# A change to a kernel

A Trainium2 kernel in Tile. Each change is traced through the code before it is run; then its result is given, and at the end why.

## The inputs

From the reference program:

~~~python
D_MODEL = 2048
BATCH = 1
SEQ = 1024
DEPTH = 1
DEC_BATCH = 8
DEC_SEQ = 16
PAST_LEN = 1024
CHUNK = 64
Q_BLOCK = 128
D_MIX = D_MODEL
D_POOL = D_MIX // 2
POOL_WINDOWS = (2, 4, 8, 16)
N_POOL_GROUPS = len(POOL_WINDOWS)
POOL_GROUP = D_POOL // N_POOL_GROUPS
POOL_HIST = max(POOL_WINDOWS) - 1
N_HEADS = 8
D_NOPE = 128
D_ROPE = 64
D_V = 128
D_MLA = N_HEADS * D_V
Q_RANK = D_MODEL // 4
KV_RANK = D_MODEL // 8
D_PLE = 256
ROPE_THETA = 10000.0
EPS = 1e-6
ATTN_SCALE = (D_NOPE + D_ROPE) ** -0.5
NEG_INF = -1e30
D_IN = 2 * D_POOL + Q_RANK + KV_RANK + D_ROPE + D_MLA
SPLIT_IDX = (D_POOL, 2 * D_POOL, 2 * D_POOL + Q_RANK, 2 * D_POOL + Q_RANK + KV_RANK,
             2 * D_POOL + Q_RANK + KV_RANK + D_ROPE)
kernel_name = 'hymba_pool_mla_streaming_step'
_drawn_inputs = setup_inputs
def setup_inputs(seed: int = 0) -> dict:
    key = jax.random.key(seed)
    ks = jax.random.split(key, 32)
    f32 = jnp.float32
    def nrm(k, shape, scale=1.0):
        return jax.random.normal(k, shape, f32) * scale
    def gain(k, n):
        return 1.0 + 0.1 * jax.random.normal(k, (DEPTH, n), f32)
    return {
        'x_prompt': nrm(ks[0], (BATCH, SEQ, D_MODEL)),
        'x_sample': nrm(ks[1], (DEC_BATCH, DEC_SEQ, D_MODEL)),
        'cache_ckv': nrm(ks[2], (DEPTH, DEC_BATCH, PAST_LEN, KV_RANK)),
        'cache_krope': nrm(ks[3], (DEPTH, DEC_BATCH, PAST_LEN, D_ROPE)),
        'state_pool': nrm(ks[4], (DEPTH, DEC_BATCH, POOL_HIST, D_POOL)),
        'p_prompt': nrm(ks[5], (DEPTH, BATCH, SEQ, D_PLE)),
        'p_sample': nrm(ks[6], (DEPTH, DEC_BATCH, DEC_SEQ, D_PLE)),
        'norm_g': gain(ks[7], D_MODEL),
        'w_in': nrm(ks[8], (DEPTH, D_MODEL, D_IN), D_MODEL ** -0.5),
        'q_norm_g': gain(ks[9], Q_RANK),
        'w_uq': nrm(ks[10], (DEPTH, Q_RANK, N_HEADS * (D_NOPE + D_ROPE)), Q_RANK ** -0.5),
        'kv_norm_g': gain(ks[11], KV_RANK),
        'w_ukv': nrm(ks[12], (DEPTH, KV_RANK, N_HEADS * (D_NOPE + D_V)), KV_RANK ** -0.5),
        'q_nope_g': gain(ks[13], D_NOPE),
        'q_rope_g': gain(ks[14], D_ROPE),
        'k_nope_g': gain(ks[15], D_NOPE),
        'k_rope_g': gain(ks[16], D_ROPE),
        'w_pool': nrm(ks[17], (DEPTH, N_POOL_GROUPS, POOL_GROUP, POOL_GROUP), POOL_GROUP ** -0.5),
        'pool_scale': gain(ks[18], D_POOL),
        'w_out': nrm(ks[19], (DEPTH, D_MIX, D_MODEL), D_MIX ** -0.5),
        'ple_norm_g': gain(ks[20], D_MODEL),
        'w_ple_gate': nrm(ks[21], (DEPTH, D_MODEL, D_MODEL), D_MODEL ** -0.5),
        'b_ple_gate': nrm(ks[22], (DEPTH, D_MODEL), 0.01),
        'w_ple': nrm(ks[23], (DEPTH, D_PLE, D_MODEL), D_PLE ** -0.5),
    }
def setup_inputs(seed=0):
    import zlib
    import numpy as np
    out = dict(_drawn_inputs(seed))
    spreads = {}
    factors = {'cache_ckv': 3.057,
     'cache_krope': 5.722,
     'q_norm_g': 8.0,
     'q_nope_g': 8.0,
     'q_rope_g': 8.0,
     'k_nope_g': 8.0,
     'ple_norm_g': 3.262,
     'b_ple_gate': 53.412}
    for name, (base, spread) in spreads.items():
        noise = np.random.default_rng([zlib.crc32(name.encode()), seed]).standard_normal(out[name].shape)
        drawn = base * np.exp(spread * noise) if base else spread * noise
        out[name] = __import__('jax').numpy.asarray(drawn.astype(out[name].dtype))
    for name, factor in factors.items():
        out[name] = (out[name] * factor).astype(out[name].dtype)
    return out
~~~

## The kernel

This version passes the check below. Parts that the changes do not touch are left out, as marked.

~~~python
from contextlib import ExitStack
import concourse.bass as bass
from concourse import mybir
F32 = mybir.dt.float32
F32R = mybir.dt.float32r
I32 = mybir.dt.int32
AF = mybir.ActivationFunctionType
ALU = mybir.AluOpType
AX = mybir.AxisListType
PSUM = bass.MemoryType.PSUM
DRAM = bass.MemoryType.DRAM
D = 2048
SEQ = 1024
NB = 8
NS = 16
NTOK = SEQ + NB * NS
P = 128
KT = D // P
TB = 384
NT = NTOK // TB
HIST = 15
H = 8
DN = 128
DR = 64
QR = 512
KVR = 256
EPS = 1e-6
SCALE = (DN + DR) ** -0.5
NEG = -1e30
RSQRT_SEED = 1597463007.0
WKC = 4
GAINS = (("norm_g", KT), ("ple_norm_g", KT), ("q_norm_g", 4), ("kv_norm_g", 2), ("b_ple_gate", KT), ("pool_scale", 8),
         ("q_nope_g", 1), ("k_nope_g", 1))
class K:
    def __init__(self, tc, io):
        self.tc, self.nc, self.io = tc, tc.nc, io
        self.n = 0
        self.queue = []
    def later(self, gen):
        if next(gen, self) is not self:
            self.queue.append(gen)
    def tick(self):
        self.queue = [g for g in self.queue if next(g, self) is not self]
    def name(self, s):
        self.n += 1
        return f"{s}_{self.n}"
    def t(self, pool, shape, tag, dt=F32, **kw):
        return pool.tile(shape, dt, tag=tag, name=self.name(tag), **kw)
    def split(self, hi, lo, src, scale=None, eng=None):
        nc = self.nc
        eng = eng or nc.vector
        if scale is None:
            nc.scalar.activation(hi, src, AF.Copy)
            eng.tensor_tensor(lo, src, hi, ALU.subtract)
        else:
            nc.scalar.activation(hi, src, AF.Copy, scale=scale)
            eng.scalar_tensor_tensor(lo, src, scale, hi, ALU.mult, ALU.subtract)
    def mm3(self, out, sh, sl, mh, ml, start, stop):
        mm = self.nc.tensor.matmul
        mm(out, sh, mh, start=start, stop=False)
        mm(out, sl, mh, start=False, stop=False)
        self.last = mm(out, sh, ml, start=False, stop=stop)
    def rsqrt(self, pool, y, v, tag):
        ve = self.nc.vector
        shape = list(y.shape)
        a = self.t(pool, shape, tag + "a")
        ve.tensor_scalar(y.bitcast(I32), v.bitcast(I32), -0.5, RSQRT_SEED, ALU.mult, ALU.add)
        for _ in range(3):
            ve.tensor_tensor(a[:], y, y, ALU.mult)
            ve.scalar_tensor_tensor(a[:], a[:], -0.5, v, ALU.mult, ALU.mult)
            ve.scalar_tensor_tensor(y, a[:], 1.5, y, ALU.add, ALU.mult)
    def spread(self, pool, ps, out, r):
        nc = self.nc
        n = r.shape[1]
        rb = self.t(pool, [P, n, P], "sq")
        nc.vector.tensor_copy(rb[:], r[:].unsqueeze(2).to_broadcast([P, n, P]))
        for j in range(n):
            nc.tensor.transpose(ps[:, j * P:(j + 1) * P], rb[:, j, :], self.ident[:])
        nc.scalar.activation(out[:], ps[:, :n * P], AF.Copy)
def load_w(k, wp, src, chunks=range(KT // WKC), scales=None, bufs=5):
    nc = k.nc
    out = {}
    for c in chunks:
        raw = k.t(wp, [P, WKC, P], "wraw", bufs=3)
        nc.sync.dma_start(raw[:], src[:, c * WKC:(c + 1) * WKC, :])
        hi = k.t(wp, [P, WKC, P], "wh", F32R, bufs=bufs)
        lo = k.t(wp, [P, WKC, P], "wl", F32R, bufs=bufs)
        if scales is None:
            k.split(hi[:], lo[:], raw[:])
        else:
            for j in range(WKC):
                kt = c * WKC + j
                k.split(hi[:, j, :], lo[:, j, :], raw[:, j, :], scales[:, kt:kt + 1])
        out[c] = (hi, lo)
    return out
def project(k, ps, w, xh, xl, kts=range(KT)):
    for i, kt in enumerate(kts):
        hi, lo = w[kt // WKC]
        j = kt % WKC
        k.mm3(ps, hi[:, j, :], lo[:, j, :], xh[:, i, :], xl[:, i, :], i == 0, i == len(kts) - 1)
def phase1(k, sc):
    tc, nc, io = k.tc, k.nc, k.io
    es, left = ExitStack(), ExitStack()
    ap = [left.enter_context(tc.tile_pool(name="p1a", bufs=1, reuse_waits="tile")),
          es.enter_context(tc.tile_pool(name="p1b", bufs=1, side="right", reuse_waits="tile"))]
    wp = es.enter_context(tc.tile_pool(name="p1w", bufs=1, side="right", reuse_waits="tile"))
    rp = es.enter_context(tc.tile_pool(name="p1r", bufs=1, side="right", reuse_waits="tile"))
    mp = es.enter_context(tc.tile_pool(name="p1m", bufs=1, space=PSUM, reuse_waits="tile"))
    xh, xl = zip(*[[k.t(ap[t > 0], [P, KT, TB], f"A{t}{x}", F32R) for x in "hl"] for t in range(NT)])
    R = [k.t(rp, [P, TB], f"R{t}") for t in range(NT)]
    def mm_bank():
        return k.t(mp, [P, 512], "mm", bufs=4)
    def aux_bank():
        return k.t(mp, [P, 512], "aux", bufs=2)
    cts = [("ckv", 20), ("ckv", 21), ("kr", 0)] + [("cq", 16 + i) for i in range(4)]
    cts += [("gp", 8 + i) for i in range(8)] + [("u", i) for i in range(8)]
    def weights(kind, ct):
        if kind != "kr":
            return load_w(k, wp, io["w_in"][ct])
        out = []
        for c in range(KT // WKC):
            raw = k.t(wp, [P, WKC, DR], "wraw", bufs=3)
            nc.sync.dma_start(raw[:], io["w_kr"][:, c * WKC:(c + 1) * WKC, :])
            hl = k.t(wp, [P, WKC, P], "wh", F32R, bufs=5)
            k.split(hl[:, :, :DR], hl[:, :, DR:], raw[:])
            out.append(hl)
        return out
    k.ones = k.t(k.cp, [P, P], "ones")
    nc.vector.memset(k.ones[:], 1.0)
    nc.scalar.activation(k.ones[:], k.ones[:], AF.Copy)
    w0 = {}
    with tc.tile_pool(name="p1x", bufs=1, side="right", reuse_waits="tile") as xp:
        for t in range(NT):
            for a, b in ([(0, 1), (1, 2)] if t == 0 else [(0, 2)]) + [(j, j + 2) for j in range(2, KT, 2)]:
                raw = k.t(xp, [P, 2, TB], "xraw", bufs=8)
                nc.sync.dma_start(raw[:, :b - a, :], io["xT"][t][:, a:b, :])
                if t == 0 and a % WKC == 0:
                    w0.update(load_w(k, wp, io["w_in"][cts[0][1]], [a // WKC]))
                if t == 0 and a == 0:
                    consts(k)
                for i in range(a, b):
                    k.split(xh[t][:, i, :], xl[t][:, i, :], raw[:, i - a, :], k.norm_g[:, i:i + 1])
    nc.sync.dma_start(k.ident[:], io["ident"])
    stats = [(k.t(rp, [P, 3, 4], f"part{t}"), k.t(rp, [P, 3], f"ssq{t}"), k.t(rp, [P, 3], f"inv{t}")) for t in range(NT)]
    def row_factor(xp, t, j):
        part, v, r = stats[t]
        for i in range(4):
            raw = k.t(xp, [P, D // 4], "xnat", bufs=3)
            nc.scalar.dma_start(raw[:], io["xN"][3 * t + j][:, i * D // 4:(i + 1) * D // 4])
            nc.scalar.activation(raw[:], raw[:], AF.Square, accum_out=part[:, j, i:i + 1])
        if j == 2:
            nc.vector.tensor_reduce(v[:], part[:], AX.X, ALU.add)
            nc.vector.tensor_scalar(v[:], v[:], 1.0 / D, EPS, ALU.mult, ALU.add)
            k.rsqrt(xp, r[:], v[:], "rs")
            yield
            yield
            yield
            k.spread(xp, aux_bank(), R[t], r)
    def latent_factor(lp, kind, t, acc):
        yield
        yield
        a = aux_bank()
        for j in range(3):
            nc.tensor.matmul(a[:, j:j + 1], acc[:, j * P:(j + 1) * P], k.ones[:, :1], start=True, stop=True)
        r = stats[t][2]
        v = k.t(lp, [P, 3], "lv")
        s = k.t(lp, [P, 3], "ls")
        nc.vector.tensor_tensor(v[:], r[:], r[:], ALU.mult)
        nc.vector.scalar_tensor_tensor(v[:], a[:, :3], 1.0 / (KVR if kind == "ckv" else QR), v[:], ALU.mult, ALU.mult)
        nc.vector.tensor_scalar_add(v[:], v[:], EPS)
        k.rsqrt(lp, s[:], v[:], "lrs")
        nc.vector.tensor_tensor(s[:], s[:], r[:], ALU.mult)
        yield
        yield
        out = k.t(lp, [P, TB], "srow")
        k.spread(lp, aux_bank(), out, s)
        nc.sync.dma_start(sc["s_" + kind][t][:], out[:])
    def gated(pool, kind, n, t, w):
        ps = mm_bank()
        project(k, ps[:, :TB], w, xh[t], xl[t])
        k.tick()
        ev = k.t(pool, [P, TB], "ev", bufs=3)
        nc.vector.tensor_tensor(ev[:], ps[:, :TB], R[t][:], ALU.mult)
        nc.scalar.activation(ev[:], ev[:], AF.Silu)
        nc.sync.dma_start(sc[kind][t][:, n, :], ev[:])
    with tc.tile_pool(name="p1c", bufs=1, side="right", reuse_waits="tile") as lp:
        kc = k.t(lp, [P, 9, DR], "kc")
        ks = k.t(lp, [P, 9, DR], "ks")
        rope_tables(k, lp, kc, ks, io["k_rope_g2"], 1.0)
        acc = {}
        for i, (kind, ct) in enumerate(cts[:7]):
            w, wn = (w0 if i == 0 else wn), weights(*cts[i + 1])
            for t in range(NT):
                ps = mm_bank()
                if kind == "kr":
                    for kt in range(KT):
                        st = w[kt // WKC][:, kt % WKC, :]
                        nc.tensor.matmul(ps[:, :TB], st, xh[t][:, kt, :], start=kt == 0, stop=False)
                        nc.tensor.matmul(ps[:, :TB], st, xl[t][:, kt, :], start=False, stop=kt == KT - 1)
                    k.tick()
                    k.later(rope_key(k, lp, aux_bank, ps, R[t], kc, ks, t, sc))
                    continue
                project(k, ps[:, :TB], w, xh[t], xl[t])
                k.tick()
                for j in range(6 * i + 2 * t, min(6 * i + 2 * t + 2, 9)):
                    k.later(row_factor(lp, *divmod(j, 3)))
                first = ct in (20, 16)
                last = ct in (21, 19)
                n = ct - (20 if kind == "ckv" else 16)
                ev = k.t(lp, [P, TB], "ev", bufs=3)
                nc.scalar.activation(ev[:], ps[:, :TB], AF.Copy)
                nc.sync.dma_start(sc[kind][t][:, n, :], ev[:])
                if first:
                    acc[t] = k.t(lp, [P, TB], f"acc{t}")
                    nc.vector.tensor_tensor(acc[t][:], ev[:], ev[:], ALU.mult)
                else:
                    sq = k.t(lp, [P, TB], "sq")
                    nc.vector.tensor_tensor(sq[:], ev[:], ev[:], ALU.mult)
                    nc.vector.tensor_tensor(acc[t][:], acc[t][:], sq[:], ALU.add)
                if last:
                    k.later(latent_factor(lp, kind, t, acc[t]))
        for i in range(2):
            w, wn = wn, weights(*cts[8 + i])
            for t in range(NT):
                gated(lp, "gp", i, t, w)
    with tc.tile_pool(name="p1p", bufs=1, side="right", reuse_waits="tile") as pp:
        inv = k.t(pp, [P, 16], "inv")
        nc.sync.dma_start(inv[:], io["inv_cnt"])
        pool = Pool(k, pp, aux_bank, inv, sc)
        late = None
        for i, (kind, ct) in enumerate(cts[9:]):
            w, wn = wn, weights(*(cts[10 + i] if 10 + i < len(cts) else ("gm", 22)))
            for t in range(NT):
# ... lines 234 to 238 left out
                if late:
                    pool.mix(*late)
                    late = None
                if ct % 2 == 0 and t == 0:
                    pool.weights(ct // 2)
                pool.tile(ct, t, ps, R[t])
                late = (ct // 2, t) if ct % 2 else None
        w, wn = wn, weights("gm", 23)
        for t in range(NT):
            gated(pp, "gm", 0, t, w)
            if t == 0:
                pool.mix(*late)
    gp = es.enter_context(tc.tile_pool(name="p1g", bufs=1, side="right", reuse_waits="tile"))
    for i in range(1, 8):
        w, wn = wn, weights("gm", 23 + i) if i < 7 else None
        for t in range(NT):
            gated(gp, "gm", i, t, w)
            if i == 7 and t == 0:
                left.close()
                yield
    es.close()
    yield
def rope_tables(k, pool, tcos, tsin, gain2, scale):
    nc, io = k.nc, k.io
    g = k.t(pool, [P, 2, DR], "ropeg")
    nc.sync.dma_start(g[:], gain2.partition_broadcast(P))
    nc.sync.dma_start(tcos[:], io["rope_cos"])
    nc.sync.dma_start(tsin[:], io["rope_sin"])
    for tab, i in ((tcos, 0), (tsin, 1)):
        gb = g[:, i:i + 1, :].to_broadcast([P, 9, DR])
        nc.vector.scalar_tensor_tensor(tab[:], tab[:], float(scale), gb, ALU.mult, ALU.mult)
def rotate(k, out, xn, tmp, c, s, eng):
    h = DR // 2
    eng.tensor_tensor(tmp[..., :h], xn[..., h:], s[..., :h], ALU.mult)
    eng.tensor_tensor(tmp[..., h:], xn[..., :h], s[..., h:], ALU.mult)
    eng.tensor_tensor(xn, xn, c, ALU.mult)
    eng.tensor_tensor(out, xn, tmp, ALU.add)
def rope_key(k, lp, aux_bank, ps, R, kc, ks, t, sc):
    nc = k.nc
    x = k.t(lp, [P, TB], "ev", bufs=3)
    nc.vector.tensor_tensor(x[:], ps[:, :TB], R[:], ALU.mult)
    yield
    a = aux_bank()
    av = a[:, :TB].rearrange("p (j c) -> p j c", j=3)
    for j in range(3):
        nc.tensor.transpose(av[:, j, :], x[:, j * P:(j + 1) * P], k.ident[:])
    hl = k.t(lp, [P, 3, P], "krhl")
    nc.scalar.activation(hl[:], av, AF.Copy)
    kr = k.t(lp, [P, 3, DR], "kr")
    nc.vector.tensor_tensor(kr[:], hl[:, :, :DR], hl[:, :, DR:], ALU.add)
    tmp = k.t(lp, [P, 3, DR], "krt")
    nc.vector.tensor_tensor(tmp[:], kr[:], kr[:], ALU.mult)
    v = k.t(lp, [P, 3], "krv")
    r = k.t(lp, [P, 3], "krr")
    nc.vector.tensor_reduce(v[:], tmp[:], AX.X, ALU.add)
    nc.vector.tensor_scalar(v[:], v[:], 1.0 / DR, EPS, ALU.mult, ALU.add)
    k.rsqrt(lp, r[:], v[:], "krs")
    nc.vector.tensor_tensor(kr[:], kr[:], r[:].unsqueeze(2).to_broadcast([P, 3, DR]), ALU.mult)
    o = k.t(lp, [P, 3, 2, DR], "kro")
    sl = slice(3 * t, 3 * t + 3)
    rotate(k, o[:, :, 0, :], kr[:], tmp[:], kc[:, sl, :], ks[:, sl, :], nc.vector)
    nc.vector.tensor_copy(o[:, :, 1, :], o[:, :, 0, :])
    nc.sync.dma_start(k.io["krope"][:, sl, :], o[:, :, 0, :])
    yield
    yield
    b = aux_bank()
    for j in range(3):
        nc.tensor.transpose(b[:, j * P:(j + 1) * P], o[:, j, :, :].rearrange("p a c -> p (a c)"), k.ident[:])
    e = k.t(lp, [P, TB], "ev", bufs=3)
    nc.scalar.activation(e[:], b[:, :TB], AF.Copy)
    nc.sync.dma_start(sc["krT2"][t][:], e[:])
class Pool:
    def __init__(self, k, pp, aux_bank, inv, sc):
        self.k, self.pp, self.aux, self.inv, self.sc = k, pp, aux_bank, inv, sc
        self.d = {}
        self.prev = None
    def weights(self, g):
        k, pp = self.k, self.pp
        raw = k.t(pp, [P, 2, 256], "pwraw")
        k.nc.sync.dma_start(raw[:], k.io["w_pool"][g])
        self.wh = k.t(pp, [P, 2, 256], "pwh", F32R)
        self.wl = k.t(pp, [P, 2, 256], "pwl", F32R)
        k.split(self.wh[:], self.wl[:], raw[:])
    def window(self, u, n, out, w, lead=()):
        k, pp, nc = self.k, self.pp, self.k.nc
        L = n + HIST
        shape = [P] + list(lead) + [L]
        cur = u
        step = 1
        i = 0
        while step < w:
            nxt = k.t(pp, shape, f"s{i % 2}")
            a = 2 * step - 1
            nc.gpsimd.tensor_tensor(nxt[..., a:L], cur[..., a:L], cur[..., a - step:L - step], ALU.add)
            cur = nxt
            step *= 2
# ... lines 335 to 337 left out
    def tile(self, ct, t, ps, R):
        k, pp, nc, io, sc = self.k, self.pp, self.k.nc, self.k.io, self.sc
# ... lines 340 to 345 left out
        if t == 0:
            nc.gpsimd.memset(u[:, :HIST], 0.0)
        else:
            nc.gpsimd.tensor_copy(u[:, :HIST], self.prev[:, TB:TB + HIST])
        self.prev = u
        nc.vector.tensor_tensor(u[:, HIST:], ps[:, :n], R[:, :n], ALU.mult)
# ... lines 352 to 365 left out
    def mix(self, g, t):
        k, pp, nc, sc = self.k, self.pp, self.k.nc, self.sc
# ... lines 368 to 373 left out
        for o in range(2):
            n = 2 * g + o
            gate = k.t(pp, [P, TB], "ev", bufs=3)
            nc.sync.dma_start(gate[:], sc["gp"][t][:, n, :])
            ps = self.aux()
            sl = slice(o * P, (o + 1) * P)
            for c in range(2):
# ... lines 381 to 383 left out
def consts(k):
    nc, io, cp = k.nc, k.io, k.cp
    n = io["gains"].shape[1]
    g = k.t(cp, [P, n], "gains")
    nc.sync.dma_start(g[:], io["gains"])
    o = 0
    for nm, w in GAINS:
        setattr(k, nm, g[:, o:o + w])
        o += w
    k.ident = k.t(cp, [P, P], "ident")
class Embed:
    def __init__(self, k, es, sc, banks, bufs=2):
        self.k, self.sc, self.banks, self.bufs = k, sc, banks, bufs
        self.at = None
        self.pl = es.enter_context(k.tc.tile_pool(name="p5a", bufs=1, side="right", reuse_waits="tile"))
        self.pp = es.enter_context(k.tc.tile_pool(name="p5p", bufs=1, space=PSUM, reuse_waits="tile"))
    def block(self, t, cts=range(KT), bank=None):
        k, nc, io, pl = self.k, self.k.nc, self.k.io, self.pl
# ... lines 402 to 421 left out
class Shared:
    def __init__(self, k):
        self.left = ExitStack()
        pl = self.left.enter_context(k.tc.tile_pool(name="mid", bufs=1, reuse_waits="tile"))
        self.wkh = k.t(pl, [P, 2, H * DN], "wkh", F32R)
        self.wkl = k.t(pl, [P, 2, H * DN], "wkl", F32R)
    def late(self, k, es):
        pr = es.enter_context(k.tc.tile_pool(name="midr", bufs=1, side="right", reuse_waits="tile"))
        NQ = H * NS
        self.qp = k.t(pr, [P, 2, NB, NQ], "qp")
        self.qr = k.t(pr, [P, NB, NQ], "qr")
        self.lnew = k.t(pr, [P, NB, NQ], "lnew")
        self.cnw = [k.t(pr, [P, KVR + 2], f"cnw{x}", F32R) for x in "hl"]
        for tl, v in zip(self.cnw, (1.0, 0.0)):
            k.nc.scalar.activation(tl[:, KVR:], k.ones[:, :2], AF.Copy, scale=v)
def phase2(k, sc, sh, fill):
    tc, nc, io = k.tc, k.nc, k.io
    NQ = H * NS
    es = ExitStack()
    pl = es.enter_context(tc.tile_pool(name="p2a", bufs=1, reuse_waits="tile"))
    def bank(tag):
        return k.t(pp, [P, 512], tag, bufs=5 if tag == "pb" else 2)
    def raw_w(shape, src):
        raw = k.t(pl, shape, "raw", bufs=2)
        nc.sync.dma_start(raw[:], src)
        return raw
    def latent(nm, j, n, g, sfx="", bufs=2):
        t, cols = blk(j)
        pool = pl if nm == "ckv" and not sfx else pq
        raw = k.t(pool, [P, n, P], "raw" + nm + sfx, bufs=bufs if nm == "ckv" else 1)
        s = k.t(pl, [P, P], "srow", bufs=2)
        nc.sync.dma_start(raw[:], sc[nm][t][:, :, cols])
        nc.sync.dma_start(s[:], sc["s_" + nm][t][:, cols])
        for i in range(n):
            nc.vector.scalar_tensor_tensor(raw[:, i, :], raw[:, i, :], g[:, i:i + 1], s[:], ALU.mult, ALU.mult)
        hi = k.t(pool, [P, n, P], nm + "h" + sfx, F32R, bufs=bufs)
        lo = k.t(pool, [P, n, P], nm + "l" + sfx, F32R, bufs=bufs)
        k.split(hi[:], lo[:], raw[:])
        if nm == "ckv":
            nc.sync.dma_start(io["ckvT"][t][:, :, cols], raw[:])
        return hi, lo, raw
    wk = (sh.wkh, sh.wkl)
    wv = (k.t(pl, [P, 2, H * DN], "wvh", F32R), k.t(pl, [P, 2, H * DN], "wvl", F32R))
    def load_kv(c):
        sl = slice((c % 2) * 512, (c % 2 + 1) * 512)
        w = (wk, wv)[c // 2]
        k.split(w[0][:, :, sl], w[1][:, :, sl], raw_w([P, 2, 512], io["w_kv"][:, :, c * 512:(c + 1) * 512])[:])
# ... lines 469 to 475 left out
    def inv_norms(*xs):
        v = k.t(pw, [P, len(xs), H], f"v{len(xs)}", bufs=2)
        r = k.t(pw, [P, len(xs), H], f"r{len(xs)}", bufs=2)
        for i, x in enumerate(xs):
            dim = x.shape[2]
            sq = k.t(pw, [P, H, dim], "sq")
            if dim == DN:
# ... lines 483 to 490 left out
    def halves(x, r):
        for c in range(2):
            hs = slice(4 * c, 4 * c + 4)
            nc.vector.tensor_tensor(x[:, hs, :], x[:, hs, :], r[:, hs, :], ALU.mult)
    def keys(j):
        ch, cl, _ = ckv[j]
        kn = k.t(pw, [P, H, DN], "kn")
        vv = k.t(pw, [P, H, DN], "vv")
        for c in range(4):
            ps = bank("pb")
            w = (wk, wv)[c // 2]
            sl = slice((c % 2) * 512, (c % 2 + 1) * 512)
            for rt in range(2):
                k.mm3(ps[:], ch[:, rt, :], cl[:, rt, :], w[0][:, rt, sl], w[1][:, rt, sl], rt == 0, rt == 1)
            hs = slice(4 * (c % 2), 4 * (c % 2) + 4)
            src = ps[:].rearrange("p (h d) -> p h d", h=4)
            if c < 2:
                nc.scalar.activation(kn[:, hs, :], src, AF.Copy)
            else:
                nc.scalar.activation(vv[:, hs, :], src, AF.Copy)
        nc.sync.dma_start(sc["v"][:, :, j, :].rearrange("h p d -> p h d"), vv[:])
        r, = inv_norms(kn[:])
        halves(kn[:], r)
        return j, kn
    def keys_out(j, kn):
        kT = k.t(pw, [P, H, P], "T", bufs=2)
        for c in range(2):
            a = bank("pt")
            for i in range(4):
                nc.tensor.transpose(a[:, i * P:(i + 1) * P], kn[:, 4 * c + i, :], k.ident[:])
            nc.scalar.activation(kT[:, 4 * c:4 * c + 4, :], a[:].rearrange("p (h d) -> p h d", h=4), AF.Copy)
        nc.sync.dma_start(sc["kT"][:, :, j * P:(j + 1) * P].rearrange("h p q -> p h q"), kT[:])
    def queries(j):
        ch, cl, _ = cq[j]
# ... lines 525 to 538 left out
    def queries_out(j, qn):
        pos = slice(j * P, (j + 1) * P)
        qT = k.t(pw, [P, H, P], "T", bufs=2)
        for c in range(2):
            a = bank("pt")
            for i in range(4):
                nc.tensor.transpose(a[:, i * P:(i + 1) * P], qn[:, 4 * c + i, :DN], k.ident[:])
            nc.scalar.activation(qT[:, 4 * c:4 * c + 4, :], a[:].rearrange("p (h d) -> p h d", h=4), AF.Copy, scale=gqk[:])
        if j < 8:
            nc.sync.dma_start(sc["qT"][:, :, pos].rearrange("h p q -> p h q"), qT[:])
        return qT
    def rotary_out(j, qr):
        pos = slice(j * P, (j + 1) * P)
        rT = k.t(pw, [P, 4, P], "rT")
        a = bank("pt")
        for i in range(4):
            nc.tensor.transpose(a[:, i * P:(i + 1) * P], qr[:, 2 * i:2 * i + 2, :].rearrange("p h d -> p (h d)"), k.ident[:])
        nc.vector.tensor_copy(rT[:], a[:].rearrange("p (h d) -> p h d", h=4))
        nc.sync.dma_start(sc["qrT"][:, :, pos].rearrange("(a h) p q -> (h p) a q", h=2), rT[:])
    def hl(tag, shape, src):
        hi, lo = k.t(pw, shape, tag + "h", F32R), k.t(pw, shape, tag + "l", F32R)
        k.split(hi[:], lo[:], src)
        return hi, lo
    def latent_queries(g, q):
        w = hl("sw", [P, 4, KVR], raw_w([P, 4, KVR], io["w_kT"][:, 4 * g:4 * g + 4, :])[:])
        for rt in range(2):
            ps = k.t(pp, [P, 4, P], "pb", bufs=5)
            rs = slice(rt * P, (rt + 1) * P)
            for i in range(4):
                k.mm3(ps[:, i, :], w[0][:, i, rs], w[1][:, i, rs], q[0][:, i, :], q[1][:, i, :], True, True)
            for i in range(4):
                hs = slice((4 * g + i) * NS, (4 * g + i + 1) * NS)
                nc.vector.tensor_copy(sh.qp[:, rt, :, hs], ps[:, i, :].rearrange("p (b s) -> p b s", b=NB))
    def own_keys(c8):
# ... lines 573 to 578 left out
        k.split(sh.cnw[0][:, :KVR], sh.cnw[1][:, :KVR], a[:, :KVR])
        kraw = raw_w([P, P], sc["krT2"][NT - 1][:, TB - P:])
        kst = k.t(pw, [P, P], "kst", F32R)
        nc.scalar.activation(kst[:], kraw[:], AF.Copy)
        nc.vector.tensor_tensor(kst[DR:, :], kraw[DR:, :], kst[DR:, :], ALU.subtract)
        v = k.t(pw, [P, H], "v1", bufs=2)
        r = k.t(pw, [P, H], "r1", bufs=2)
        for c in range(2):
            ps = bank("pb")
            sl = slice(c * 512, (c + 1) * 512)
            for rt in range(2):
                k.mm3(ps[:], ch[:, rt, :], cl[:, rt, :], wk[0][:, rt, sl], wk[1][:, rt, sl], rt == 0, rt == 1)
            sq = k.t(pw, [P, 4, DN], "sq")
            nc.scalar.activation(sq[:], ps[:].rearrange("p (h d) -> p h d", h=4), AF.Square)
            nc.vector.tensor_reduce(v[:, 4 * c:4 * c + 4], sq[:], AX.X, ALU.add)
        nc.vector.tensor_scalar(v[:], v[:], 1.0 / DN, EPS, ALU.mult, ALU.add)
        k.rsqrt(pw, r[:], v[:], "rs")
        for c in range(2):
            bs = slice(4 * c, 4 * c + 4)
            q = hl("sw", [P, 2, 4, NQ], sh.qp[:, :, bs, :])
            qr = hl("sq", [P, 4 * NQ], sh.qr[:, bs, :].rearrange("p b q -> p (b q)"))
            ps, ro = bank("pb"), bank("pb")
            for rt in range(2):
# ... lines 602 to 605 left out
            for i in range(4):
                nc.vector.tensor_tensor(sh.lnew[:, 4 * c + i, :].rearrange("p (h s) -> p h s", s=NS),
                                        ps[:, i * NQ:(i + 1) * NQ].rearrange("p (h s) -> p h s", s=NS),
                                        r[:].unsqueeze(2).to_broadcast([P, H, NS]), ALU.mult)
            lv = sh.lnew[:, bs, :].rearrange("p b q -> p (b q)")
            nc.vector.tensor_tensor(lv, lv, ro[:], ALU.add)
        nc.vector.tensor_tensor(sh.lnew[:], sh.lnew[:], mask[:].unsqueeze(2).to_broadcast([P, NB, NQ]), ALU.add)
    def rotary8():
        raw = k.t(pl, [P, H, P], "raw", bufs=2)
        for i in range(2):
            nc.sync.dma_start(raw[i * DR:(i + 1) * DR], sc["qrT"][:, :, SEQ:].rearrange("h p q -> p h q"))
        for h in range(H):
            nc.gpsimd.tensor_copy(sh.qr[:, :, h * NS:(h + 1) * NS], raw[:, h, :].rearrange("p (b s) -> p b s", b=NB))
    yield
    pp = es.enter_context(tc.tile_pool(name="p2p", bufs=1, space=PSUM, reuse_waits="tile"))
    pq = es.enter_context(tc.tile_pool(name="p2c", bufs=1, reuse_waits="tile"))
    pw = es.enter_context(tc.tile_pool(name="p2b", bufs=1, reuse_waits="tile"))
# ... lines 623 to 632 left out
    def key_steps(j):
        kp = keys(j)
        yield
        keys_out(*kp)
    def query_steps(j):
        _, qn, qr = queries(j)
        yield
        yield
        qT = queries_out(j, qn)
        if j == 8:
            q8.extend(hl(("sq", "q8")[g], [P, 4, P], qT[:, 4 * g:4 * g + 4, :]) for g in range(2))
        yield
        yield
        rotary_out(j, qr)
        if j == 8:
            rotary8()
    def run(gen):
        k.tick()
        k.later(gen)
# ... lines 652 to 660 left out
    for j in range(2, 8):
# ... lines 662 to 667 left out
        run(query_steps(j))
    yield
    while k.queue:
        k.tick()
    es.close()
    yield
def out_units(k, pl, pp, wp, sc):
    nc, io = k.nc, k.io
    mix = [(k.t(pl, [P, 8, TB], f"M{t}h", F32R), k.t(pl, [P, 8, TB], f"M{t}l", F32R)) for t in range(NT)]
    def fill(t, cs):
        for c in cs:
            raw = k.t(pl, [P, TB], "mraw", bufs=6)
            nc.sync.dma_start(raw[:], sc["mixp"][t][:, c, :])
            k.split(mix[t][0][:, c, :], mix[t][1][:, c, :], raw[:], eng=(nc.gpsimd, nc.vector)[c % 2])
    state = {"last": False}
    def units():
        w = load_w(k, wp, io["w_out"][0], range(2), bufs=4)
        for ct in range(KT):
            wn = load_w(k, wp, io["w_out"][ct + 1], range(2), bufs=4) if ct + 1 < KT else None
            for t in range(NT):
# ... lines 688 to 692 left out
                nc.sync.dma_start(sc["hp"][t][:, ct, :], h[:])
                yield
            w = wn
    return fill, units(), state
def attend_prompt(k, sc):
    tc, nc, io = k.tc, k.nc, k.io
    es, left = ExitStack(), ExitStack()
    pl = left.enter_context(tc.tile_pool(name="p3a", bufs=1, reuse_waits="tile"))
    HW = 512
    krh = k.t(pl, [P, SEQ], "krh", F32R)
    krl = k.t(pl, [P, SEQ], "krl", F32R)
    def rope_keys():
        for t in range(NT):
            n = min(TB, SEQ - t * TB)
            raw = k.t(pl, [P, HW], "raw", bufs=4)
            nc.sync.dma_start(raw[:, :n], sc["krT2"][t][:, :n])
            sl = slice(t * TB, t * TB + n)
            k.split(krh[:, sl], krl[:, sl], raw[:, :n], eng=nc.gpsimd)
    def load(h, f):
        cols = slice(f * HW, (f + 1) * HW)
        eng = nc.gpsimd
        def pair(tag, src, shape):
            raw = k.t(pl, shape, "raw", bufs=4)
            nc.sync.dma_start(raw[:], src)
            hi = k.t(pl, shape, tag + "h", F32R, bufs=3)
            lo = k.t(pl, shape, tag + "l", F32R, bufs=3)
            k.split(hi[:], lo[:], raw[:], eng=eng)
            return hi, lo
        q = pair("q", sc["qT"][h][:, cols], [P, HW])
        kk = pair("k", sc["kT"][h][:, cols], [P, HW])
        raw = k.t(pl, [P, HW], "raw", bufs=4)
        for i in range(2):
            nc.sync.dma_start(raw[i * DR:(i + 1) * DR, :], sc["qrT"][h][:, cols])
        st = k.t(pl, [P, HW], "stk", F32R, bufs=3)
        nc.scalar.activation(st[:], raw[:], AF.Copy)
        eng.tensor_tensor(st[DR:, :], raw[DR:, :], st[DR:, :], ALU.subtract)
        v = pair("v", sc["v"][h][:, f * 4:(f + 1) * 4, :], [P, 4, DN])
        return q, kk, st, v
    class Head:
        def __init__(self, h, first):
            self.h = h
            self.parts = [first]
            self.pts = {}
            self.gate = k.t(wl, [P, SEQ], "gate")
            self.out = k.t(wl, [P, SEQ], "out")
            for t in range(NT):
                n = min(TB, SEQ - t * TB)
                nc.sync.dma_start(self.gate[:, t * TB:t * TB + n], sc["gm"][t][:, h, :n])
# ... lines 741 to 761 left out
        def turn(self, j, e):
            qq = slice((j % 2) * P, (j % 2 + 1) * P)
            for c in range(0, j + 1, 4):
                n = min(4, j + 1 - c)
                if (j // 2, c) not in self.pts:
                    self.pts[j // 2, c] = [k.t(wl, [P, 4, 256], f"pt{x}", F32R, bufs=3) for x in "hl"]
                pth, ptl = self.pts[j // 2, c]
                tp = k.t(pp, [P, 4, P], "t", bufs=2)
                for x in range(n):
                    nc.tensor.transpose(tp[:, x, :], e[:, (c + x) * P:(c + x + 1) * P], k.ident[:])
                nc.scalar.activation(pth[:, :n, qq], tp[:, :n, :], AF.Copy)
                nc.vector.tensor_tensor(ptl[:, :n, qq], tp[:, :n, :], pth[:, :n, qq], ALU.subtract)
# ... lines 774 to 789 left out
    rope_keys()
    yield
    wp = es.enter_context(tc.tile_pool(name="w", bufs=1, side="right", reuse_waits="tile"))
    fs = ExitStack()
    fp = fs.enter_context(tc.tile_pool(name="p3f", bufs=1, side="right", reuse_waits="tile"))
    pp = fs.enter_context(tc.tile_pool(name="p3p", bufs=1, space=PSUM, reuse_waits="tile"))
    wl = left.enter_context(tc.tile_pool(name="p3b", bufs=1, reuse_waits="tile"))
# ... lines 797 to 817 left out
    left.close()
    yield wp
    state["last"] = True
    for _ in units:
        pass
    fs.close()
    yield
    es.close()
    yield
def blk(j):
    t, o = divmod(j, TB // P)
    return t, slice(o * P, (o + 1) * P)
def attend_samples(k, sc, sh, between, fill):
    tc, nc, io = k.tc, k.nc, k.io
    es = ExitStack()
    bp = es.enter_context(tc.tile_pool(name="p4w", bufs=1, side="right", reuse_waits="tile"))
    kp = tc.tile_pool(name="p4k", bufs=1, reuse_waits="tile")
    kb = kp.__enter__()
    pp = es.enter_context(tc.tile_pool(name="p4p", bufs=1, space=PSUM, reuse_waits="tile"))
    NQ = H * NS
    NK = 9
    HK = 4
    KW = 448
    wkh, wkl, qp, qr, lnew, cnw = sh.wkh, sh.wkl, sh.qp, sh.qr, sh.lnew, sh.cnw
    def heads(a):
        return a.rearrange("p (h s) -> p h s", s=NS)
    def queries(b):
        m = m3[b % 2]
        k.split(m[0][:, :, P:], m[1][:, :, P:], qp[:, :, b, :])
        qhl = k.t(kb, [P, 2 * NQ], "qhl", F32R, bufs=2)
        k.split(qhl[:, :NQ], qhl[:, NQ:], qr[:, b, :])
        return m, qhl
    def keys(b, f):
        cols = slice(f * HK * P, (f + 1) * HK * P)
        raw = k.t(kb, [P, 2, HK * P], "raw", bufs=2)
        nc.sync.dma_start(raw[:], io["cache_T"][b][:, :, cols])
        ch = k.t(kb, [P, 2, HK * P], "ch", F32R, bufs=3)
        cl = k.t(kb, [P, 2, HK * P], "cl", F32R, bufs=3)
        k.split(ch[:], cl[:], raw[:], eng=nc.gpsimd if b + f else nc.vector)
        kraw = k.t(kb, [P, HK * P], "kraw", bufs=2)
        for i in range(2):
            nc.sync.dma_start(kraw[i * DR:(i + 1) * DR, :], io["cache_krT"][b][:, cols])
        ks = k.t(kb, [P, HK * P], "ks", F32R, bufs=2)
        nc.scalar.activation(ks[:], kraw[:], AF.Copy)
        nc.vector.tensor_tensor(ks[DR:, :], kraw[DR:, :], ks[DR:, :], ALU.subtract)
        return ch, cl, ks
    def scores(b, f, l, q, ch, cl, ks):
        m, qhl = q
        v = k.t(kb, [P, HK, H], "v", bufs=2)
        ls = k.t(bp, [P, HK, 3 * NQ], "ls", bufs=2)
        for j in range(HK):
            c = slice(j * P, (j + 1) * P)
            ps = k.t(pp, [P, 3, 512], "k", bufs=2)
            for g in range(3):
                n = KW if g < 2 else P + NQ
                for rt in range(2):
                    if g < 2:
                        mh, ml = wkh[:, rt, g * KW:(g + 1) * KW], wkl[:, rt, g * KW:(g + 1) * KW]
                    else:
                        mh, ml = m[0][:, rt, :], m[1][:, rt, :]
                    k.mm3(ps[:, g, :n], ch[:, rt, c], cl[:, rt, c], mh, ml, rt == 0, rt == 1)
            sh.last = nc.tensor.matmul(ps[:, 2, 2 * P:], ks[:, c], qhl[:], start=True, stop=True)
            sq = k.t(kb, [P, H * DN], "sq", bufs=2)
            nc.scalar.activation(sq[:, :2 * KW].rearrange("p (g c) -> p g c", g=2), ps[:, :2, :KW], AF.Square)
            nc.scalar.activation(sq[:, 2 * KW:], ps[:, 2, :P], AF.Square)
            nc.vector.tensor_reduce(v[:, j, :], sq[:].rearrange("p (h d) -> p h d", h=H), AX.X, ALU.add)
            nc.scalar.activation(ls[:, j, :], ps[:, 2, P:], AF.Copy)
        r = k.t(kb, [P, HK, H], "r", bufs=2)
        nc.vector.tensor_scalar(v[:], v[:], 1.0 / DN, EPS, ALU.mult, ALU.add)
        k.rsqrt(kb, r[:], v[:], "rs")
        for j in range(HK):
            nc.vector.tensor_tensor(heads(l[:, f * HK + j, :]), heads(ls[:, j, :NQ]),
                                    r[:, j, :].unsqueeze(2).to_broadcast([P, H, NS]), ALU.mult)
        lv = l[:, f * HK:(f + 1) * HK, :]
        eng = nc.vector if b == NB - 1 and f else nc.gpsimd
        eng.tensor_tensor(lv, lv, ls[:, :, NQ:2 * NQ], ALU.add)
        eng.tensor_tensor(lv, lv, ls[:, :, 2 * NQ:], ALU.add)
    def weigh(b, l):
        ns = []
        for f in range(2):
            raw = k.t(bp, [P, HK, KVR], "raw", bufs=2)
            nc.sync.dma_start(raw[:], io["cache_n"][b][:, f * HK:(f + 1) * HK, :])
            n = cn[(2 * b + f) % 3]
            k.split(n[0][:, :, :KVR], n[1][:, :, :KVR], raw[:], eng=nc.gpsimd)
            ns.append(n)
        mx = k.t(bp, [P, NQ], "mx")
        nc.vector.tensor_reduce(mx[:], l[:].rearrange("p k q -> p q k"), AX.X, ALU.max)
        a = k.t(pp, [P, P], "aux")
        nc.tensor.transpose(a[:], mx[:], k.ident[:])
        m = k.t(bp, [P, 1], "m")
        nc.vector.tensor_reduce(m[:], a[:], AX.X, ALU.max)
        mb = k.t(bp, [P, P], "mb")
        nc.vector.tensor_copy(mb[:], m[:].to_broadcast([P, P]))
        a = k.t(pp, [P, 1, P], "aux")
        nc.tensor.transpose(a[:, 0, :], mb[:], k.ident[:])
        eh = k.t(bp, [P, NK, NQ], "eh", F32R)
        el = k.t(bp, [P, NK, NQ], "el", F32R)
        for c in range(0, NK, 3):
            lc = l[:, c:c + 3, :]
            nc.vector.tensor_tensor(lc, lc, a[:].to_broadcast([P, 3, NQ]), ALU.subtract)
            nc.scalar.activation(lc, lc, AF.Exp)
            k.split(eh[:, c:c + 3, :], el[:, c:c + 3, :], lc)
        o = k.t(pp, [P, KVR + 2], "aux")
        for j in range(NK):
            mh, ml = [x[:, j % HK, :] for x in ns[j // HK]] if j < 8 else [x[:] for x in cnw]
# ... lines 923 to 925 left out
        on = k.t(bp, [P, KVR], "on")
        nc.vector.tensor_scalar_mul(on[:], o[:, :KVR], rs[:])
        a = k.t(pp, [P, 2, P], "aux")
        for rt in range(2):
            nc.tensor.transpose(a[:, rt, :], on[:, rt * P:(rt + 1) * P], k.ident[:])
# ... lines 931 to 943 left out
    for b in range(NB):
# ... lines 945 to 950 left out
        between(b)
        nc.gpsimd.tensor_copy(l[:, 8, :], lnew[:, b, :])
        pend = (b, l)
    kp.__exit__(None, None, None)
    yield
    weigh(*pend)
    with tc.issue_after(sh.last.ins):
# ... lines 958 to 961 left out
        raw = k.t(bp, [P, 2, 2 * DN], "raw", bufs=2)
# ... lines 963 to 966 left out
        ps = k.t(pp, [P, 3, 512], "k", bufs=2)[:, 0, :2 * P].rearrange("p (a q) -> p a q", a=2)
# ... lines 968 to 978 left out
    es.close()
    yield
def phase5(k, sc, wp):
    tc, nc, io = k.tc, k.nc, k.io
    es = ExitStack()
    ep = es.enter_context(tc.tile_pool(name="p6e", bufs=1, reuse_waits="tile"))
    ms = ExitStack()
    mp = ms.enter_context(tc.tile_pool(name="p6m", bufs=1, reuse_waits="tile"))
    def bank():
        return k.t(pp, [P, 512], "mm", bufs=7)
    def ev():
        return k.t(ep, [P, TB], "ev", bufs=5)
    def block(pool, t, tag, n):
        return k.t(pool, [P, n, TB], f"{tag}{t}h", F32R), k.t(pool, [P, n, TB], f"{tag}{t}l", F32R)
    def fill(b, c, src):
        raw = ev()
        nc.sync.dma_start(raw[:], src)
        k.split(b[0][:, c, :], b[1][:, c, :], raw[:])
    mix = [block(mp, t, "M", KT // 2) for t in range(NT)]
    for t in range(NT):
        for c in range(KT // 2):
            fill(mix[t], c, sc["mixm"][t][:, c, :])
    yield
    pp = es.enter_context(tc.tile_pool(name="p6p", bufs=1, space=PSUM, reuse_waits="tile"))
    ap = es.enter_context(tc.tile_pool(name="p6a", bufs=1, side="right", reuse_waits="tile"))
    res = [block(ap, t, "A", KT) for t in range(NT - 1)]
    acc = [k.t(ep, [P, TB], f"R{t}") for t in range(NT)]
    half = range(KT // 2, KT)
    def w_out(ct):
        return load_w(k, wp, io["w_out"][ct], (2, 3), bufs=4)
    def w_gate(ct):
        return load_w(k, wp, io["w_ple_gate"][ct], scales=k.ple_norm_g, bufs=4)
    w = w_out(0)
    for ct in range(KT):
        wn = w_out(ct + 1) if ct + 1 < KT else None
        for t in range(NT):
            ps = bank()
            project(k, ps[:, :TB], w, *mix[t], half)
            h = ev()
            nc.sync.dma_start(h[:], sc["hp"][t][:, ct, :])
            nc.vector.tensor_tensor(h[:], ps[:, :TB], h[:], ALU.add)
            if t < NT - 1:
                k.split(res[t][0][:, ct, :], res[t][1][:, ct, :], h[:])
            else:
                nc.sync.dma_start(sc["h"][:, ct, :], h[:])
            if ct == 0:
                nc.scalar.activation(acc[t][:], h[:], AF.Square)
            else:
                sq = k.t(ep, [P, TB], "sq")
                nc.scalar.activation(sq[:], h[:], AF.Square)
                nc.gpsimd.tensor_tensor(acc[t][:], acc[t][:], sq[:], ALU.add)
        w = wn
    ms.close()
    w = w_gate(0)
    lp = es.enter_context(tc.tile_pool(name="p6l", bufs=1, reuse_waits="tile"))
    res.append(block(lp, NT - 1, "A", KT))
    for c in range(KT):
        fill(res[-1], c, sc["h"][:, c, :])
    R = acc
    for t in range(NT):
        a = k.t(pp, [P, 512], "aux")
        for j in range(3):
            nc.tensor.matmul(a[:, j:j + 1], acc[t][:, j * P:(j + 1) * P], k.ones[:, :1], start=True, stop=True)
        v = k.t(ep, [P, 3], "v", bufs=2)
        r = k.t(ep, [P, 3], "r", bufs=2)
        nc.vector.tensor_scalar(v[:], a[:, :3], 1.0 / D, EPS, ALU.mult, ALU.add)
        k.rsqrt(ep, r[:], v[:], "rs")
        k.spread(ep, k.t(pp, [P, 512], "aux"), R[t], r)
    for ct in range(KT):
        wn = w_gate(ct + 1) if ct + 1 < KT else None
        for t in range(NT):
            hi, lo = res[t]
            ps = bank()
            project(k, ps[:, :TB], w, hi, lo)
            e, g = ev(), ev()
            nc.sync.dma_start(e[:], sc["ple"][t][:, ct, :])
            h = ev()
            nc.gpsimd.tensor_tensor(h[:], hi[:, ct, :], lo[:, ct, :], ALU.add)
            nc.vector.tensor_tensor(g[:], ps[:, :TB], R[t][:], ALU.mult)
            nc.scalar.activation(g[:], g[:], AF.Sigmoid, bias=k.b_ple_gate[:, ct:ct + 1])
            nc.vector.tensor_tensor(g[:], g[:], e[:], ALU.mult)
            nc.vector.tensor_tensor(g[:], g[:], h[:], ALU.add)
            nc.sync.dma_start(io["yT"][ct][:, t, :], g[:])
        w = wn
    es.close()
    yield
def scratch(dp, k):
    sc = {}
    for n, w in (("ckv", 2), ("cq", 4), ("gp", 8), ("gm", 8), ("mixp", 8), ("mixm", 8), ("hp", KT), ("ple", KT)):
        sc[n] = [k.t(dp, [P, w, TB], f"{n}{t}") for t in range(NT)]
    for n in ("s_ckv", "s_cq", "krT2"):
        sc[n] = [k.t(dp, [P, TB], f"{n}{t}") for t in range(NT)]
    sc["h"] = k.t(dp, [P, KT, TB], "h2")
    sc["kT"] = k.t(dp, [H, DN, SEQ], "kT")
    sc["v"] = k.t(dp, [H, P, 8, DN], "v")
    sc["qT"] = k.t(dp, [H, DN, SEQ], "qT")
    sc["qrT"] = k.t(dp, [H, DR, NTOK], "qrT")
    return sc
def layer(tc, io):
    k = K(tc, io)
    with tc.tile_pool(name="dram", bufs=1, space=DRAM) as dp, tc.tile_pool(name="const", bufs=1) as cp:
# ... lines 1080 to 1093 left out
            def between(b):
                if b == 0:
                    embed.block(1, range(8, 16))
# ... lines 1097 to 1108 left out
def layouts(np, i):
# ... lines 1110 to 1119 left out
    def tiles(a):
        r, n = a.shape
        return c(a.reshape(r // P, P, n // P, P).transpose(2, 1, 0, 3))
    def cols(a):
        return c(a.reshape(-1, P).T)
    o["w_in"] = tiles(wn)
# ... lines 1126 to 1131 left out
    o["w_pool"] = c(i["w_pool"][0].reshape(4, 2, P, 256).transpose(0, 2, 1, 3))
    o["gains"] = np.concatenate([cols(i[n]) for n, _ in GAINS], axis=1)
    for n in ("q_rope_g", "k_rope_g"):
        g = i[n][0]
# ... lines 1136 to 1138 left out
    o["cache_n"] = c(ck.reshape(NB, 8, P, KVR).transpose(0, 2, 1, 3))
    o["cache_T"] = c(ck.reshape(NB, 1024, 2, P).transpose(0, 3, 2, 1))
    o["cache_krT"] = c(i["cache_krope"][0].transpose(0, 2, 1))
    o["ident"] = np.eye(P, dtype=np.float32)
    pos = np.concatenate([np.arange(SEQ), np.tile(np.arange(1024, 1024 + NS), NB)]).astype(np.float32)
# ... lines 1144 to 1148 left out
    o["inv_cnt"] = np.tile(np.float32(1) / np.arange(1, 17, dtype=np.float32), (P, 1))
# ... lines 1150 to 1152 left out
_OUTS = {"yT": (KT, P, NT, TB), "ckvT": (NT, P, 2, TB), "krope": (P, 9, DR), "npool": (8, P, 9, HIST)}
def results(np, r):
    c = np.ascontiguousarray
    y = r["yT"].transpose(2, 3, 0, 1).reshape(NTOK, D)
    ckv = r["ckvT"].transpose(0, 3, 2, 1).reshape(NTOK, KVR)
    kr = r["krope"].transpose(1, 0, 2).reshape(NTOK, DR)
    pool = r["npool"].transpose(2, 3, 0, 1).reshape(9, HIST, 8 * P)
    return (c(y[:SEQ].reshape(1, SEQ, D)), c(y[SEQ:].reshape(NB, NS, D)),
            c(ckv[:SEQ].reshape(1, 1, SEQ, KVR)), c(kr[:SEQ].reshape(1, 1, SEQ, DR)), c(pool[:1].reshape(1, 1, HIST, 8 * P)),
            c(ckv[SEQ:].reshape(1, NB, NS, KVR)), c(kr[SEQ:].reshape(1, NB, NS, DR)),
            c(pool[1:].reshape(1, NB, HIST, 8 * P)))
def kernel(**inputs):
    import numpy as np
# ... lines 1166 to 1170 left out
    io = {n: nc.dram_tensor(n, a.shape, F32, kind="ExternalInput").ap() for n, a in arrays.items()}
    for n, s in _OUTS.items():
        io[n] = nc.dram_tensor(n, s, F32, kind="ExternalOutput").ap()
# ... lines 1174 to 1178 left out
~~~

## The check

Each version is built for the chip and then run in the instruction-level simulator with its race detector on. The run must end, and the outputs must be finite and agree with the reference within bounds. A version can fail by a data race, a semaphore race, a deadlock, NaN or inf, wrong values, a read of memory that it has not written, or a refusal by the build. The simulator fills memory that was never written with NaN and refuses most reads of bytes that still belong to an earlier tile. Tile gives a tile its slot at its first write; tiles of one tag take their slots in the order in which the code first writes them, while other ready work may be reordered; a deadlock over slots is found when the kernel is built. The race detector takes semaphore waits and drains, with what follows from them, as order. Queue order serves between TensorE's matmuls and transposes, except in the row-tile case below; on another engine it does not order a compute instruction's write after an earlier compute instruction's read, whatever the distance. It also counts as data races, when nothing orders them, two engines on one PSUM bank and 32-partition quadrant, reads included; two matmuls from different row tiles of one tiling mode into one bank and quadrant; and two Pool instructions in which different Q7 cores both read or both write the same 16 partitions, the cores being counted from each operand's start partition. A wait on an engine's compute instruction covers its earlier compute instructions. Most reads of SBUF or PSUM bytes last written under another tensor's name are refused, padding included.

## Change 1, to the kernel above

~~~diff
--- before.py
+++ after.py
@@ -36,6 +36,7 @@
         self.tc, self.nc, self.io = tc, tc.nc, io
         self.n = 0
         self.queue = []
+        self.wide = 1
     def later(self, gen):
         if next(gen, self) is not self:
             self.queue.append(gen)
@@ -69,11 +70,14 @@
             ve.tensor_tensor(a[:], y, y, ALU.mult)
             ve.scalar_tensor_tensor(a[:], a[:], -0.5, v, ALU.mult, ALU.mult)
             ve.scalar_tensor_tensor(y, a[:], 1.5, y, ALU.add, ALU.mult)
-    def spread(self, pool, ps, out, r):
+    def widen(self, pool, r):
+        n = r.shape[1]
+        rb = self.t(pool, [P, n, P], "sq", bufs=self.wide)
+        self.nc.vector.tensor_copy(rb[:], r[:].unsqueeze(2).to_broadcast([P, n, P]))
+        return rb
+    def spread(self, ps, out, rb):
         nc = self.nc
-        n = r.shape[1]
-        rb = self.t(pool, [P, n, P], "sq")
-        nc.vector.tensor_copy(rb[:], r[:].unsqueeze(2).to_broadcast([P, n, P]))
+        n = rb.shape[1]
         for j in range(n):
             nc.tensor.transpose(ps[:, j * P:(j + 1) * P], rb[:, j, :], self.ident[:])
         nc.scalar.activation(out[:], ps[:, :n * P], AF.Copy)
@@ -152,10 +156,10 @@
             nc.vector.tensor_reduce(v[:], part[:], AX.X, ALU.add)
             nc.vector.tensor_scalar(v[:], v[:], 1.0 / D, EPS, ALU.mult, ALU.add)
             k.rsqrt(xp, r[:], v[:], "rs")
-            yield
-            yield
-            yield
-            k.spread(xp, aux_bank(), R[t], r)
+            rb = k.widen(xp, r)
+            for _ in range(4):
+                yield
+            k.spread(aux_bank(), R[t], rb)
     def latent_factor(lp, kind, t, acc):
         yield
         yield
@@ -170,10 +174,12 @@
         nc.vector.tensor_scalar_add(v[:], v[:], EPS)
         k.rsqrt(lp, s[:], v[:], "lrs")
         nc.vector.tensor_tensor(s[:], s[:], r[:], ALU.mult)
+        rb = k.widen(lp, s)
+        yield
         yield
         yield
         out = k.t(lp, [P, TB], "srow")
-        k.spread(lp, aux_bank(), out, s)
+        k.spread(aux_bank(), out, rb)
         nc.sync.dma_start(sc["s_" + kind][t][:], out[:])
     def gated(pool, kind, n, t, w):
         ps = mm_bank()
@@ -849,14 +855,15 @@
         return m, qhl
     def keys(b, f):
         cols = slice(f * HK * P, (f + 1) * HK * P)
+        eng = nc.sync if b + f else nc.gpsimd
         raw = k.t(kb, [P, 2, HK * P], "raw", bufs=2)
-        nc.sync.dma_start(raw[:], io["cache_T"][b][:, :, cols])
+        eng.dma_start(raw[:], io["cache_T"][b][:, :, cols])
         ch = k.t(kb, [P, 2, HK * P], "ch", F32R, bufs=3)
         cl = k.t(kb, [P, 2, HK * P], "cl", F32R, bufs=3)
         k.split(ch[:], cl[:], raw[:], eng=nc.gpsimd if b + f else nc.vector)
         kraw = k.t(kb, [P, HK * P], "kraw", bufs=2)
         for i in range(2):
-            nc.sync.dma_start(kraw[i * DR:(i + 1) * DR, :], io["cache_krT"][b][:, cols])
+            eng.dma_start(kraw[i * DR:(i + 1) * DR, :], io["cache_krT"][b][:, cols])
         ks = k.t(kb, [P, HK * P], "ks", F32R, bufs=2)
         nc.scalar.activation(ks[:], kraw[:], AF.Copy)
         nc.vector.tensor_tensor(ks[DR:, :], kraw[DR:, :], ks[DR:, :], ALU.subtract)
@@ -1043,7 +1050,7 @@
         r = k.t(ep, [P, 3], "r", bufs=2)
         nc.vector.tensor_scalar(v[:], a[:, :3], 1.0 / D, EPS, ALU.mult, ALU.add)
         k.rsqrt(ep, r[:], v[:], "rs")
-        k.spread(ep, k.t(pp, [P, 512], "aux"), R[t], r)
+        k.spread(k.t(pp, [P, 512], "aux"), R[t], k.widen(ep, r))
     for ct in range(KT):
         wn = w_gate(ct + 1) if ct + 1 < KT else None
         for t in range(NT):
~~~

### Trace

1. The diff by hunk.
 - `K.__init__`: new attribute `self.wide = 1`.
 - `spread` is split. `widen` allocates `rb` ([P, n, P], tag "sq", `bufs=self.wide`) and writes it on VectorE. `spread(ps, out, rb)` transposes it into PSUM and copies it out.
 - `row_factor`: `widen` now runs right after `rsqrt`, then four yields replace three, then `spread`. Touches "sq" of p1c, "aux", `R[t]`.
 - `latent_factor`: `widen` before the yields, which go from two to three after it. Touches "sq", "aux", "srow".
 - `keys` of `attend_samples`: the loads of b = 0, f = 0 move from SP to GpSimd. Touches "raw", "kraw".
 - `phase5`: same work with the split call. Touches "sq" of p6e and "aux" of p6p.

2. Operands of `widen`. The copy reads `r[:]` broadcast over the free dimension and writes an SBUF fp32 tile, as the old `spread` did. For n = 3 the tile has 3 × 128 × 4 = 1536 bytes per partition, the size of the [P, TB] "sq" tiles (384 × 4 = 1536). With `wide` equal to 1 the tag keeps one slot, so no space is added. The transposes read the same bytes through `rb[:, j, :]`. Legality closes here.

3. The tick arithmetic. `later` runs a generator to its first yield; each `tick` advances every queued generator once, in queue order. Number the passes of the first loop n = 3i + t. The row-factor range is `range(6 * i + 2 * t, min(6 * i + 2 * t + 2, 9))`: n = 0 gives 0, 1; n = 1 gives 2, 3; n = 2 gives 4, 5; n = 3 gives 6, 7; n = 4 gives 8. Only j = 2 within a tile yields, so generators are queued at n = 1 (t = 0), n = 2 (t = 1) and n = 4 (t = 2). Call their tiles rb0, rb1, rb2. With four yields the spreads run in the ticks of n = 5, n = 6 and n = 8.

4. Does any reader of `R[t]` now come before its writer? The first are the `rope_key` calls, `nc.vector.tensor_tensor(x[:], ps[:, :TB], R[:], ALU.mult)`, made after the tick of n = 6, 7, 8 for t = 0, 1, 2. R0 is written at n = 5, R1 at n = 6, R2 in the tick of n = 8, just before `k.later(rope_key(...))`. Each write precedes its read in the code, so this closes, with no spare pass for R2.

5. Who else uses "sq" of `lp` while a wide tile is held? The loop has `sq = k.t(lp, [P, TB], "sq")` for every `ckv` or `cq` pass that is not `first`. For ct = 20 (n = 0 to 2) `first` holds and no such tile exists. For ct = 21 (n = 3 to 5) there is one per pass: sq3, sq4, sq5. The first writes of the tag in code order are therefore rb0 (n = 1), rb1 (n = 2), sq3 (n = 3), rb2 (n = 4, in `later`, before that pass's square), sq4 (n = 4), then L0 (the `widen` of the latent factor of t = 0, tick of n = 5), then sq5. One slot serves all of them.

6. What each one waits for. rb1 waits for the release of rb0, whose last readers are the transposes at n = 5. sq3 waits for the release of rb1, whose last readers are the transposes at n = 6. A wait on later code is not yet a deadlock: other ready work may be reordered, so TensorE could run those transposes early. The question is whether the transposes of rb1 themselves need anything that follows sq3.

7. The PSUM side. The transposes of rb1 write an "aux" tile, `k.t(mp, [P, 512], "aux", bufs=2)`. The generators queued are rf0 (n = 1), rf1 (n = 2), lat0 (n = 3), rf2 and lat1 (n = 4), lat2 (n = 5). lat0 yields at n = 3 and in the tick of n = 4, and resumes in the tick of n = 5. So in the tick of n = 5, rf0 writes aux 1 (transposes of rb0), and lat0 then writes aux 2 with `nc.tensor.matmul(a[:, j:j + 1], acc[:, j * P:(j + 1) * P], k.ones[:, :1], start=True, stop=True)`. In the tick of n = 6, rf1 writes aux 3 (transposes of rb1).

8. What aux 2 needs. It reads acc[0]. At n = 3 the code runs `nc.vector.tensor_tensor(acc[t][:], acc[t][:], sq[:], ALU.add)` with sq3, before `k.later(latent_factor(lp, kind, t, acc[t]))`. So the first write of aux 2 needs sq3 to have been written.

9. The chain closes. sq3's first write waits for rb1's release. rb1's release waits for the transposes into aux 3. Tiles of one tag are first written in code order, so aux 3's first write follows aux 2's. Aux 2's first write waits for acc[0], hence for sq3. Both tags are fixed in code order, so reordering other ready work does not break the ring. Two aux slots do not help: the order of first writes binds, even with a slot free after R0's copy.

10. Did the old code have this ring? There `rb` was allocated inside `spread`, with its transposes directly behind it and its aux tile next in order. R0 was spread at n = 4, R1 at n = 5 and R2 at n = 7. No "sq" tile stood between an `rb` and its reader, so sq3 waited on nothing that came later. The ring is made by holding the single slot across ticks.

11. A second ring of the same form. sq4 follows rb2 in the tag, and rb2's transposes come at n = 8. lat1, queued at n = 4, writes its aux at n = 6 from acc[1], which needs sq4. That aux precedes rb2's aux. So rings 1 and 2 both exist, and `self.wide = 1` is the only value the diff gives; none of the unchanged lines can set a name that the diff introduces.

12. The GpSimd loads. At b + f = 0, `eng` is `nc.gpsimd` for fp32 to fp32 copies with no transpose or cast; the Trainium skill's DMA page allows plain DMAs from that queue (SWDGE). The split and the kraw copy read the same tiles under Tile's own semaphores. The page's warning about descriptor starvation under VectorE's 2-port modes concerns time only. Nothing fails here.

13. phase5. `k.widen(ep, r)` is evaluated before `spread` runs, and its transposes follow at once, with no other "sq" tile between. The aux tile is taken before but first written by those transposes. This closes.

14. Weighing. The ring of step 9 depends on tag order and data alone, so it is met on every schedule, and earlier than anything else. The forecast is that slot allocation in phase 1 cannot finish and the build reports a deadlock.

Verdict before the run: it deadlocks (chance of passing: 3 in 100).

### Result

The version deadlocked.

~~~text
DeadlockException: Deadlock detected!
Tile ev_205_960 (needed by I-961, InstTensorTensor from kernel.py::285) is waiting for a slot of tag 'ev' of pool 'p1c' (bufs=3); all of that tag's slots are held by ev_166_704, ev_175_786, ev_184_869.
Tile sq_167_707 (needed by I-708, InstTensorTensor from kernel.py::224) is waiting for a slot of tag 'sq' of pool 'p1c' (bufs=1); all of that tag's slots are held by sq_146_604.
Tile lv_201_941 (needed by I-943, InstTensorTensor from kernel.py::172) is waiting for a slot of tag 'lv' of pool 'p1c' (bufs=1); all of that tag's slots are held by lv_180_850.
Tile wh_238_1141 (needed by I-1143, InstActivation from kernel.py::54) is waiting for a slot of tag 'wh' of pool 'p1w' (bufs=5); all of that tag's slots are held by wh_187_877, wh_190_883, wh_193_889, wh_196_895, wh_235_1135.
Tile wraw_273_1387 (needed by I-1388, InstDMACopy from kernel.py::89) is waiting for a slot of tag 'wraw' of pool 'p1w' (bufs=3); all of that tag's slots are held by wraw_237_1139, wraw_240_1145, wraw_243_1151.
Tile mm_261_1258 (needed by I-1259, InstMatmult from kernel.py::61) is waiting for a slot of tag 'mm' of pool 'p1m' (bufs=4); all of that tag's slots are held by mm_198_899, mm_206_962, mm_221_1053, mm_246_1157.
If the tiles on a line above must be live at the same time, raise bufs= for their tag or give some of them another tag.
  line 1181, in kernel: with tile.TileContext(nc, schedule_with_timeline_sim=True) as tc:
~~~

## Trying a fix

Step 9 found this ring: sq_167_707, needed by the InstTensorTensor at kernel.py::224, is the first square, and sq_146_604 holding the one slot is rb1. The repair tried here parts the squares from held wide tiles and gives those two slots; phase 5 can keep one.

~~~diff
--- before.py
+++ after.py
@@ -37,5 +37,5 @@
         self.n = 0
         self.queue = []
-        self.wide = 1
+        self.wide = 2
     def later(self, gen):
         if next(gen, self) is not self:
@@ -71,7 +71,7 @@
             ve.scalar_tensor_tensor(a[:], a[:], -0.5, v, ALU.mult, ALU.mult)
             ve.scalar_tensor_tensor(y, a[:], 1.5, y, ALU.add, ALU.mult)
-    def widen(self, pool, r):
+    def widen(self, pool, r, bufs=1):
         n = r.shape[1]
-        rb = self.t(pool, [P, n, P], "sq", bufs=self.wide)
+        rb = self.t(pool, [P, n, P], "sq", bufs=bufs)
         self.nc.vector.tensor_copy(rb[:], r[:].unsqueeze(2).to_broadcast([P, n, P]))
         return rb
@@ -157,5 +157,5 @@
             nc.vector.tensor_scalar(v[:], v[:], 1.0 / D, EPS, ALU.mult, ALU.add)
             k.rsqrt(xp, r[:], v[:], "rs")
-            rb = k.widen(xp, r)
+            rb = k.widen(xp, r, k.wide)
             for _ in range(4):
                 yield
@@ -175,5 +175,5 @@
         k.rsqrt(lp, s[:], v[:], "lrs")
         nc.vector.tensor_tensor(s[:], s[:], r[:], ALU.mult)
-        rb = k.widen(lp, s)
+        rb = k.widen(lp, s, k.wide)
         yield
         yield
@@ -221,5 +221,5 @@
                     nc.vector.tensor_tensor(acc[t][:], ev[:], ev[:], ALU.mult)
                 else:
-                    sq = k.t(lp, [P, TB], "sq")
+                    sq = k.t(lp, [P, TB], "srow")
                     nc.vector.tensor_tensor(sq[:], ev[:], ev[:], ALU.mult)
                     nc.vector.tensor_tensor(acc[t][:], acc[t][:], sq[:], ALU.add)
~~~

Squares now share "srow", whose tiles are consumed at once, so no square waits for a held tile. With two wide slots, rb2 waits for rb0, L0 for rb1, and L1 for L0's or rb2's transposes in pass 8; those aux tiles follow only statistics and rope work that needs neither L1 nor L2. Pool p1c grows by 1536 bytes per partition, against roughly 4000 estimated free; left-out allocations are the main risk. Chance of passing: 86 in 100.

The patched version passed the check.

The run confirms that two slots for the widened tiles, with the squares moved to "srow", remove the ring and fit in memory; it was not made on a chip. The patch cures the fault and keeps both early `widen` calls. The squares now share a tag with the factor rows: a later square may wait for the store of a factor row. The forecast's free-space figure was an estimate over left-out allocations. The GpSimd loads passed only together with the rest.

## Why change 1 failed

Tiles of one tag take their slots in the order in which the code first writes them, and other ready work cannot change that; the check states this rule. It binds "sq" and "aux" alike. Before the change `spread` wrote its tile directly ahead of the transposes, so no first write of "sq" stood between that tile and its reader, and one slot was enough.

On a chip. The build stops while the instructions are being ordered, so no program exists and nothing reaches a chip.

The trace in hindsight. Steps 5 to 9 decided it. The spreads in passes 5, 6 and 8, the resumptions of the latent factors in pass 5 and later, and the old spreads in passes 4, 5 and 7 hold on a recount. The build bears out that reordering other ready work does not break the ring. The second ring, of step 11, also follows from the code, but the message does not show it separately; the patched version lacks it, since the squares no longer share a tag with the widened tiles. Steps 12 and 13 were not reached by the failing build; the patched version keeps those lines and passes with them.

To carry over. When a tile's write is moved ahead of yields while its reader stays behind them, list every other tile of that tag first written in between, and check whether the reader waits for one of them, through its data or through the order of first writes in another tag, such as that of its PSUM tile. If it does, and the tag has no slot for that tile while the moved tile is held, there is a ring.
